# A change to a kernel

A Trainium2 kernel in Tile. Each change is traced through the code before it is run; then its result is given, and at the end why.

## The inputs

From the reference program:

~~~python
D_MODEL = 1024
BATCH = 1
SEQ = 1024
DEPTH = 1
CHUNK = 64
LEFT_CHUNKS = 8
BAND = (LEFT_CHUNKS + 1) * CHUNK
Q_BLOCK = 128
MLA_HEADS = 8
MLA_Q_RANK = 256
MLA_KV_RANK = 128
MLA_NOPE = 64
MLA_ROPE = 32
MLA_QK = MLA_NOPE + MLA_ROPE
MLA_V = 64
ROPE_THETA = 10000.0
CA_HEADS = 8
CA_HEAD_DIM = 64
REL_CLIP = 128
D_MIX = MLA_HEADS * MLA_V + CA_HEADS * CA_HEAD_DIM
D_IN = MLA_Q_RANK + MLA_KV_RANK + MLA_ROPE + 3 * CA_HEADS * CA_HEAD_DIM
D_FF = 2816
CONV_WIDTH = 3
N_MOD = 6
EPS = 1e-6
NEG_INF = -1e30
kernel_name = "hybrid_mla_chunkband_convffn_adaln"
_drawn_inputs = setup_inputs
def setup_inputs(seed: int = 0) -> dict:
    key = jax.random.key(seed)
    ks = jax.random.split(key, 24)
    f32 = jnp.float32
    def nrm(k, shape, fan_in):
        return jax.random.normal(k, shape, f32) * (fan_in ** -0.5)
    def gain(k, shape):
        return 1.0 + 0.05 * jax.random.normal(k, shape, f32)
    L = DEPTH
    x = jax.random.normal(ks[0], (BATCH, SEQ, D_MODEL), f32)
    c = jax.random.normal(ks[1], (BATCH, D_MODEL), f32)
    offsets = jax.random.randint(ks[2], (BATCH, 1), 0, 4096, dtype=jnp.int32)
    positions = (offsets + jnp.arange(SEQ, dtype=jnp.int32)[None, :]).astype(jnp.int32)
    return {
        "x": x,
        "c": c,
        "positions": positions,
        "w_ada": nrm(ks[3], (L, D_MODEL, N_MOD * D_MODEL), D_MODEL),
        "b_ada": 0.02 * jax.random.normal(ks[4], (L, N_MOD * D_MODEL), f32),
        "g_attn_norm": gain(ks[5], (L, D_MODEL)),
        "w_in": nrm(ks[6], (L, D_MODEL, D_IN), D_MODEL),
        "g_q_latent": gain(ks[7], (L, MLA_Q_RANK)),
        "g_kv_latent": gain(ks[8], (L, MLA_KV_RANK)),
        "w_q_up": nrm(ks[9], (L, MLA_Q_RANK, MLA_HEADS * MLA_QK), MLA_Q_RANK),
        "w_kv_up": nrm(ks[10], (L, MLA_KV_RANK, MLA_HEADS * (MLA_NOPE + MLA_V)), MLA_KV_RANK),
        "g_mla_q": gain(ks[11], (L, MLA_QK)),
        "g_mla_k": gain(ks[12], (L, MLA_QK)),
        "g_ca_q": gain(ks[13], (L, CA_HEAD_DIM)),
        "g_ca_k": gain(ks[14], (L, CA_HEAD_DIM)),
        "rel_bias": 0.5 * jax.random.normal(ks[15], (L, CA_HEADS, 2 * REL_CLIP + 1), f32),
        "w_out": nrm(ks[16], (L, D_MIX, D_MODEL), D_MIX),
        "g_mlp_norm": gain(ks[17], (L, D_MODEL)),
        "w_up": nrm(ks[18], (L, D_MODEL, 2 * D_FF), D_MODEL),
        "conv_w": nrm(ks[19], (L, CONV_WIDTH, 2 * D_FF), CONV_WIDTH),
        "conv_b": 0.02 * jax.random.normal(ks[20], (L, 2 * D_FF), f32),
        "w_down": nrm(ks[21], (L, D_FF, D_MODEL), D_FF),
    }
def setup_inputs(seed=0):
    import zlib
    import numpy as np
    out = dict(_drawn_inputs(seed))
    spreads = {}
    factors = {'g_attn_norm': 8.0,
     'g_q_latent': 8.0,
     'g_kv_latent': 5.771,
     'g_mla_q': 8.0,
     'g_mla_k': 8.0,
     'g_ca_q': 8.0,
     'g_ca_k': 8.0,
     'conv_b': 18.254,
     'g_mlp_norm': 6.295}
    for name, (base, spread) in spreads.items():
        noise = np.random.default_rng([zlib.crc32(name.encode()), seed]).standard_normal(out[name].shape)
        drawn = base * np.exp(spread * noise) if base else spread * noise
        out[name] = __import__('jax').numpy.asarray(drawn.astype(out[name].dtype))
    for name, factor in factors.items():
        out[name] = (out[name] * factor).astype(out[name].dtype)
    return out
~~~

## The kernel

This version passes the check below. Parts that the changes do not touch are left out, as marked.

~~~python
import math
from contextlib import ExitStack
import numpy as np
import concourse.bacc as bacc
import concourse.bass as bass
import concourse.tile as tile
from concourse import mybir
from concourse.bass_utils import run_bass_kernel_spmd
from concourse.masks import make_identity
F32 = mybir.dt.float32
F32R = mybir.dt.float32r
F16 = mybir.dt.float16
# ... lines 13 to 16 left out
AX = mybir.AxisListType
PSUM = bass.MemoryType.PSUM
MUL, ADD, SUB, MIN, MAX = ALU.mult, ALU.add, ALU.subtract, ALU.min, ALU.max
P = 128
D = 1024
S = 1024
NT = S // P
ND = D // P
# ... lines 25 to 27 left out
BIG = 1e30
QR, KVR, ROPE, NOPE, VD = 256, 128, 32, 64, 64
QK = NOPE + ROPE
HD = 64
# ... lines 32 to 44 stand in the diff
C_RB = 159
C_CV = 167
NC_PACK = C_CV + 44 * 4
TWO_PI = 2.0 * math.pi
# ... lines 49 to 51 left out
def layer_kernel(ctx, tc, I, out):
    nc = tc.nc
    pe, act, dve, pool, sp = nc.tensor, nc.scalar, nc.vector, nc.gpsimd, nc.sync
    def f32(ap):
        return ap.bitcast(F32)
    def scale_pool(o, i, s):
        pool.tensor_scalar(o, i, s, 1.0, op0=MUL, op1=MUL)
    def hi_of(eng, o, i):
        if eng == "a":
            act.activation(o, i, AF.Copy)
        elif eng == "p":
            pool.tensor_scalar(o, i, 1.0, 0.0, op0=MUL, op1=ADD)
        else:
            dve.tensor_copy(o, i)
    def lo_of(eng, o, i, hi):
        (pool if eng == "p" else dve).tensor_tensor(o, i, f32(hi), op=SUB)
    cst = ctx.enter_context(tc.tile_pool(name="cst", bufs=1))
    dram = ctx.enter_context(tc.tile_pool(name="dram", bufs=1, space=bass.MemoryType.DRAM))
    oT_d = dram.tile([ND, P, S], F32, name="oT_d")
    part_d = dram.tile([NT, P, D], F32, name="part_d")
    ga_d = dram.tile([P, D], F32, name="ga_d")
    x1_d = dram.tile([NT, P, D], F32, name="x1_d")
    g_d = dram.tile([NF, P, S], F32, name="g_d")
    pk = cst.tile([P, NC_PACK], F32, name="pk")
    sp.dma_start(pk[:], I["pack"])
    pos_i = cst.tile([P, NT], I32, name="pos_i")
    sp.dma_start(pos_i[:], I["pos"])
    ident = cst.tile([P, P], F32, name="ident")
    make_identity(nc, ident)
    ones = cst.tile([P, P], F32, name="ones")
# ... lines 82 to 87 stand in the diff
    gk_ca = cst.tile([P, 1], F32, name="gk_ca")
    dve.scalar_tensor_tensor(gk_ca[:], pk[:, C_CAQ:C_CAQ + 1], -(HD ** -0.5),
                             pk[:, C_CAK:C_CAK + 1], op0=MUL, op1=MUL)
    gk_m = cst.tile([P, 1], F32, name="gk_m")
    dve.scalar_tensor_tensor(gk_m[:QK], pk[:QK, C_MQ:C_MQ + 1], -(QK ** -0.5),
                             pk[:QK, C_MK:C_MK + 1], op0=MUL, op1=MUL)
    dve.memset(gk_m[NOPE:QK], -(QK ** -0.5))
    def rsqrt_mean(r, ss, n, cols=None):
        sc = ss if cols is None else ss[:, cols]
        pool.tensor_scalar(sc, sc, 1.0 / n, EPS, op0=MUL, op1=ADD)
        pool.tensor_tensor(r, ss, nhalf[:].to_broadcast(list(r.shape)), op=ALU.pow)
    right = tc.tile_pool(name="hw", bufs=1, side="right")
    hw = right.__enter__()
    att_pg = tc.tile_pool(name="apg", bufs=1, side="left")
    apg = att_pg.__enter__()
# ... lines 103 to 106 left out
    psA = tc.tile_pool(name="psA", bufs=1, space=PSUM)
    ps = psA.__enter__()
    startp = tc.tile_pool(name="start", bufs=1, side="left")
    st = startp.__enter__()
    def rtile(name, shape=(P, 512), dt=F32):
        return apg.tile(list(shape), dt, name=name, tag="R", bufs=4)
    def qtile(name):
        return apg.tile([P, 512], F32, name=name, tag="sq", bufs=2)
    def atile(name):
        return apg.tile([P, 256], F32, name=name, tag="A", bufs=3)
    def pgtile(shape, dt, name):
        return apg.tile(shape, dt, name=name, tag="pg", bufs=6)
    def gemm3(pt, pairs, start=True, stop=True):
        n = len(pairs)
        for i, (sh, sl, mh, ml) in enumerate(pairs):
            pe.matmul(pt, sh, mh, start=(start and i == 0), stop=False)
            pe.matmul(pt, sh, ml, start=False, stop=False)
            pe.matmul(pt, sl, mh, start=False, stop=(stop and i == n - 1))
    trail = []
    def gemm3_f(pt, pairs, step=GSTEP):
# ... lines 127 to 135 left out
    def load_w(name, src, ncol, he="a", ssw=None):
        tiles = []
        for k in range(ND):
            if ncol <= 256:
                w = hw.tile([P, 2, 256], F32R, name=f"{name}s{k}", tag="ws", bufs=16)
                hi, lo = w[:, 0, :ncol], w[:, 1, :ncol]
            else:
                wh = hw.tile([P, 512], F32R, name=f"{name}h{k}", tag="ws", bufs=16)
                wl = hw.tile([P, 512], F32R, name=f"{name}l{k}", tag="ws", bufs=16)
                hi, lo = wh[:, :ncol], wl[:, :ncol]
# ... lines 146 to 171 left out
    sp.dma_start(csb[:], I["c_rep"])
    act.activation(csb[:], csb[:], AF.Silu)
    bsc = st.tile([P, ND], F32, name="bsc")
    dve.tensor_scalar(bsc[:], pk[:, C_B + 8:C_B + 16], 1.0, None, op0=ADD)
    load_ada(0)
    for t in range(NT):
        xt = xs[t]
        junk = st.tile([P, D], mybir.dt.bfloat16, name=f"xj{t}", tag="hv", bufs=2)
        act.activation(junk[:], xt[:], AF.Square, accum_out=ssx[:, t:t + 1])
# ... lines 181 to 187 stand in the diff
            return buf[cnt[0] // 4 % 6][:, cnt[0] % 4]
        def rnd(src, q):
            o = T()
            dve.tensor_scalar(o, src, q, MAGIC, op0=MUL, op1=ADD)
            dve.tensor_scalar(o, o, MAGIC, None, op0=SUB)
            return o
        def fma(n, c, b):
            o = T()
            dve.scalar_tensor_tensor(o, n, c, b, op0=MUL, op1=ADD)
            return o
        p1 = _grid(TWO_PI, 2.0 ** -9)
# ... lines 199 to 212 left out
        nm = rnd(rem, 2.0 ** -8)
        lo = fma(nm, -(2.0 ** 8), rem)
        tot = reduce(lo)
        for n, w in ((nh, 2.0 ** 20), (nm, 2.0 ** 8)):
            c = w - round(w / TWO_PI) * TWO_PI
            c1 = _grid(c, 2.0 ** -9)
# ... lines 219 to 232 left out
        for tab, c0 in ((tabq, C_RQ), (tabk, C_RK)):
# ... lines 234 to 240 left out
    def mod_transpose(src, k, h, row, pspool, psum_tag, pb, hpool, tag, tmp, nbuf, heng, leng):
        pt = pspool.tile([P, 512], F32, name=f"ht_ps{row}_{k}_{h}", tag=psum_tag, bufs=pb)
        for j in range(4):
            pe.transpose(pt[:, j * P:(j + 1) * P], src(j), ident[:])
        pg = hpool.tile([P, 2, 512], F32R, name=f"hT{row}_{k}_{h}", tag=tag, bufs=nbuf)
        a, b = modT[:, row, k:k + 1], modT[:, row + 1, k:k + 1]
        v = tmp.tile([P, 512], F32, name=f"hv{row}_{k}_{h}", tag="hv", bufs=2)
        if heng == "a":
            act.activation(pg[:, 0], pt[:], AF.Identity, scale=a, bias=b)
        act.activation(v[:], pt[:], AF.Identity, scale=a, bias=b)
        if heng != "a":
            hi_of(heng, pg[:, 0], v[:])
        lo_of(leng, pg[:, 1], v[:], pg[:, 0])
# ... lines 254 to 260 stand in the diff
        tmp = cst.tile([P, 1], F32, name=f"adat{d}", tag="adat", bufs=2)
        for i, (init, o) in enumerate(((bsc[:, d:d + 1], tmp[:]), (pk[:, C_B + d:C_B + d + 1], modT[:, 1, d:d + 1]))):
            w = wada[2 * d + i]
            dve.tensor_tensor_reduce(w[:], w[:], csb[:], 1.0, init, MUL, ADD, accum_out=o)
        dve.tensor_tensor(modT[:, 0, d:d + 1], tmp[:], pk[:, C_GA + d:C_GA + d + 1], op=MUL)
        for h in range(2):
            hT[d, h] = mod_transpose(lambda j: xs[4 * h + j][:, d * P:(d + 1) * P], d, h, 0, ps, ("T", "pv")[h], 1,
                                     hw, "hT", st, 16, "ap"[h], "pv"[h])
# ... lines 269 to 277 stand in the diff
    def pow2_scale(nm, ssw, b2, n, fac):
        t = cst.tile([P, 3, ND], F32, name=f"vs{nm}")
        dve.tensor_tensor(t[:, 0, :n], ssw, b2, op=MUL)
        pt = ps.tile([P, 512], F32, name=f"vsp{nm}", tag="mm", bufs=2)
        pe.matmul(pt[:, :n], ones[:], t[:, 0, :n], start=True, stop=True)
        dve.tensor_reduce(t[:, 1, 0:1], pt[:, :n], axis=AX.X, op=ADD)
        dve.tensor_scalar(t[:, 1, 0:1], t[:, 1, 0:1], fac, 1e-30, op0=MUL, op1=ADD)
        pool.tensor_tensor(t[:, 1, 1:2], t[:, 1, 0:1], nhalf[:], op=ALU.pow)
        ab = cst.tile([P, 2], F32, name=f"vab{nm}")
        dve.tensor_scalar(t[:, 2, 0:1].bitcast(I32), t[:, 1, 1:2].bitcast(I32), 0x7F800000, None, op0=ALU.bitwise_and)
        dve.reciprocal(t[:, 2, 1:2], t[:, 2, 0:1])
# ... lines 289 to 295 stand in the diff
    hb2 = cst.tile([P, ND], F32, name="hb2")
    dve.tensor_tensor(hb2[:], modT[:, 0, :], modT[:, 0, :], op=MUL)
    dve.scalar_tensor_tensor(hb[:], hb[:], 1.0 / D, hb2[:], op0=MUL, op1=ADD)
    gb2 = cst.tile([P, 1], F32, name="gb2")
    dve.tensor_tensor(gb2[:], pk[:, C_GKL:C_GKL + 1], pk[:, C_GKL:C_GKL + 1], op=MUL)
    def qk_norm(src_psum, nm, qn, j0):
        raw = rtile(f"raw{nm}")
        act.activation(raw[:], src_psum, AF.Copy)
        sq = qtile(f"sq{nm}")
        act.activation(sq[:], raw[:], AF.Square)
        ss = cst.tile([P, 8], F32, name=f"ss{nm}", tag="ss", bufs=4)
        r = cst.tile([P, 8], F32, name=f"r{nm}", tag="rr", bufs=4)
        dve.tensor_reduce(ss[:], sq[:].rearrange("p (a b) -> p a b", a=8), axis=AX.X, op=ADD)
        rsqrt_mean(r[:], ss[:], HD)
        pool.tensor_tensor(qn[:, j0:j0 + 2, :].rearrange("p t (a b) -> p (t a) b", a=4),
                           raw[:].rearrange("p (a b) -> p a b", a=8),
                           r[:].unsqueeze(2).to_broadcast([P, 8, HD]), op=MUL)
    def proj2(pt, t0, w, ncol):
        for i in range(2):
            h, j = divmod(t0 + i, 4)
            sl = slice(j * P, (j + 1) * P)
            yield from gemm3_f(pt[:, i * ncol:(i + 1) * ncol],
                               [(hT[k, h][:, 0, sl], hT[k, h][:, 1, sl]) + w[k] for k in range(ND)])
    qns, vts = {}, {}
    def f_qk(p):
        w = load_w(f"wq{p}_", I["w_qk"][p], 256)
        for h in range(2):
            qns[p, h] = pgtile([P, 4, 256], F32, f"qn{p}_{h}")
        for t in range(0, NT, 2):
# ... lines 325 to 330 stand in the diff
        for t in range(0, NT, 2):
# ... lines 332 to 352 stand in the diff
                acc = atile(f"aacc{m}_{n}")
                c0 = m * D + n * 256
                for k in range(ND):
                    w = atile(f"aw{m}_{n}_{k}")
                    sp.dma_start(w[:], I["w_ada"][k * P:(k + 1) * P, c0:c0 + 256])
                    if k == 0:
                        dve.tensor_scalar(acc[:], w[:], cs[:, 0:1], None, op0=MUL)
                    else:
                        dve.scalar_tensor_tensor(acc[:], w[:], cs[:, k:k + 1], acc[:], op0=MUL, op1=ADD)
# ... lines 362 to 365 left out
                pt = ps.tile([P, 512], F32, name=f"p_ada{m}_{n}", tag="mm", bufs=2)
# ... lines 367 to 380 left out
    def gate_bcast(pt, acc, c0, w, alloc):
        br = alloc(f"brow{c0}")
# ... lines 383 to 395 left out
    def f_m():
        w = load_w("wm_", I["w_m"], NM)
        lat = {}
        for t in range(NT):
            h, j = divmod(t, 4)
            sl = slice(j * P, (j + 1) * P)
            pt = ps.tile([P, 512], F32, name=f"mp_{t}", tag="mm", bufs=2)
# ... lines 403 to 407 left out
            r = cst.tile([P, 2], F32, name=f"mr_{t}", tag="rr", bufs=4)
            act.activation(sq[:, :QR], raw[:, :QR], AF.Square, accum_out=ss[:, 0:1])
            act.activation(sq[:, QR:QR + KVR], raw[:, QR:QR + KVR], AF.Square, accum_out=ss[:, 1:2])
            act.activation(sq[:, QR + KVR:NM], raw[:, QR + KVR:NM], AF.Square, accum_out=ssr[:, t:t + 1])
            pool.tensor_scalar(ss[:, 0:1], ss[:, 0:1], 1.0 / QR, EPS, op0=MUL, op1=ADD)
            rsqrt_mean(r[:], ss[:], KVR, cols=slice(1, 2))
            pool.tensor_scalar(raw[:, :QR], raw[:, :QR], r[:, 0:1], 1.0, op0=MUL, op1=MUL)
            pool.tensor_scalar(raw[:, QR:QR + KVR], raw[:, QR:QR + KVR], r[:, 1:2], 1.0, op0=MUL, op1=MUL)
            rope_apply(kr[:, t:t + 1, :], raw[:, QR + KVR:NM].unsqueeze(1), tabk, t, 1, raw[:, NM:NM + 64])
            lat[t] = raw
            if j == 3:
                for b in range(3):
                    ptt = ps.tile([P, 512], F32, name=f"lt_ps{h}_{b}", tag="T", bufs=TB)
                    for jj in range(4):
                        pe.transpose(ptt[:, jj * P:(jj + 1) * P], lat[4 * h + jj][:, b * P:(b + 1) * P], ident[:])
                    pg = pgtile([P, 2, 512], F32R, f"latT{h}_{b}")
                    gain = pk[:, C_GQL + b:C_GQL + b + 1]
                    act.activation(pg[:, 0], ptt[:], AF.Copy, scale=gain)
                    dve.scalar_tensor_tensor(pg[:, 1], ptt[:], gain, f32(pg[:, 0]), op0=MUL, op1=SUB)
                    latT[b, h] = pg
                    yield 436
    G = {}
    def g4(shape, dt, name):
        return G["4"].tile(shape, dt, name=name, tag="G4", bufs=8)
    def g3(shape, dt, name):
        return G["3"].tile(shape, dt, name=name, tag="G3", bufs=16)
    mq, mk, mv = {}, {}, {}
    def f_up(gr):
        if gr == 0:
            right.__exit__(None, None, None)
            for i in "4v3":
                G["cm" + i] = tc.tile_pool(name="gp" + i, bufs=1, side="right", reuse_waits="tile")
# ... lines 440 to 448 left out
        raw = qtile(f"wkr{gr}")
# ... lines 450 to 452 left out
        act.activation(junk[:, 0:256].rearrange("p (a b) -> p a b", a=4),
                       raw[:].rearrange("p (a b) -> p a b", a=4)[:, :, NOPE:], AF.Square, accum_out=ssw[:])
        vscale["m", gr] = pow2_scale(f"m{gr}", ssw[:], gb2[:], 1, float(KVR))
        sc = vscale["m", gr][0]
        wk = g4([P, 2, 512], F32R, f"wk{gr}")
        hi_of("a", wk[:, 0], raw[:])
        lo_of("p", wk[:, 1], raw[:], wk[:, 0])
        for t in range(NT):
            h, j = divmod(t, 4)
            sl = slice(j * P, (j + 1) * P)
# ... lines 463 to 469 stand in the diff
            raw = rtile(f"uqr{gr}_{t}")
            act.activation(raw[:, :384], pt[:, :384], AF.Copy)
            sq = qtile(f"usq{gr}_{t}")
            act.activation(sq[:, :384], raw[:, :384], AF.Square)
            ss = cst.tile([P, 4], F32, name=f"uss{gr}_{t}", tag="ss", bufs=4)
            r = cst.tile([P, 4], F32, name=f"ur{gr}_{t}", tag="rr", bufs=4)
            dve.tensor_reduce(ss[:], sq[:, :384].rearrange("p (a b) -> p a b", a=4), axis=AX.X, op=ADD)
            rsqrt_mean(r[:], ss[:], QK)
            q_t = mq[gr, t // 2][:, t % 2]
            dve.tensor_tensor(q_t, raw[:, :384].rearrange("p (a b) -> p a b", a=4),
                              r[:].unsqueeze(2).to_broadcast([P, 4, QK]), op=MUL)
            rope_apply(q_t[:, :, NOPE:], q_t[:, :, NOPE:], tabq, t, 4, raw[:, 0:256])
            pt = ps.tile([P, 512], F32, name=f"ku{gr}_{t}", tag="mm", bufs=2)
            yield from gemm3_f(pt[:], [(latT[2, h][:, 0, sl], latT[2, h][:, 1, sl], wk[:, 0], wk[:, 1])])
            p4 = pt[:].rearrange("p (a b) -> p a b", a=4)
# ... lines 485 to 493 stand in the diff
            r = cst.tile([P, 4], F32, name=f"kr{gr}_{t}", tag="rr", bufs=4)
            dve.tensor_reduce(ss[:], s3, axis=AX.X, op=ADD)
            pool.tensor_tensor(ss[:], ss[:], ssr[:, t:t + 1].to_broadcast([P, 4]), op=ADD)
            rsqrt_mean(r[:], ss[:], QK)
            k_t = mk[gr, t // 2][:, t % 2]
            dve.tensor_tensor(k_t[:, :, 0:NOPE], r3, r[:].unsqueeze(2).to_broadcast([P, 4, NOPE]), op=MUL)
            pool.tensor_tensor(k_t[:, :, NOPE:], kr[:, t:t + 1, :].to_broadcast([P, 4, ROPE]),
# ... lines 501 to 512 left out
    def f_oca():
        for n in range(2):
            ws = load_wo(4, n, "a", "p")
            for t in range(NT):
                lo = rtile(f"cl{t}_{n}", (P, 4, P), F32R)
                hi = rtile(f"ch{t}_{n}", (P, 4, P), F32R)
                sp.dma_start(f32(lo[:]), oT_d[4:8, :, t * P:(t + 1) * P].rearrange("k p t -> p k t"))
                hi_of("a", hi[:], f32(lo[:]))
                lo_of("p", lo[:], f32(lo[:]), hi[:])
                pt = ps.tile([P, 512], F32, name=f"oc{t}_{n}", tag="mm", bufs=2)
                yield from gemm3_f(pt[:], [(hi[:, k], lo[:, k], ws[k][:, 0], ws[k][:, 1]) for k in range(4)])
# ... lines 524 to 670 stand in the diff
        return u
    fillers = [("v0", f_v(0)), ("qk1", f_qk(1)), ("qk2", f_qk(2)), ("v1", f_v(1)), ("qk3", f_qk(3)),
               ("m", f_m()), ("up0", f_up(0)), ("up1", f_up(1)), ("oca", f_oca())]
    done = set()
    side = [f_ada()]
    nside = [0]
    def fill_step():
        while fillers:
            key, gen = fillers[0]
            try:
                c = next(gen)
            except StopIteration:
                done.add(key)
                fillers.pop(0)
                continue
            if key not in ("v0", "up0", "up1", "oca"):
                nside[0] += c
                while nside[0] > 2000:
# ... lines 689 to 692 left out
    def need(keys):
        for k in keys:
            while k not in done:
                fill_step()
                if not fillers:
                    break
    debt = [0.0]
    def pace(cost, ratio):
        debt[0] += cost * ratio
        while debt[0] > 0:
            c = fill_step()
            if c is None:
# ... lines 705 to 727 stand in the diff
    wo = [load_wo(0, n, "a", "v" if n else "p") for n in range(2)]
    att.__exit__(None, None, None)
    att_pg.__exit__(None, None, None)
    psA.__exit__(None, None, None)
    G["cm3"].__exit__(None, None, None)
    G["cmv"].__exit__(None, None, None)
# ... lines 734 to 746 left out
        pt = ps2.tile([P, 512], F32, name=f"ht_ps2_{k}_{h}", tag="hT", bufs=2)
# ... lines 748 to 752 left out
    def bpage(nm, k, v, le):
        pg = hpools[-1].tile([P, 2, 512], F32R, name=f"{nm}_{k}")
# ... lines 755 to 762 left out
    for t in range(NT):
        lo = gb.tile([P, 4, P], F32R, name=f"ol{t}", tag="ol", bufs=3)
        hi = gb.tile([P, 4, P], F32R, name=f"oh{t}", tag="oh", bufs=3)
# ... lines 766 to 770 left out
        pa = gb.tile([P, D], F32, name=f"pa{t}", tag="pa", bufs=3)
        sp.dma_start(pa[:], part_d[t])
        pt = ps2.tile([P, 1024], F32, name=f"op{t}", tag="op", bufs=3)
# ... lines 774 to 814 left out
        return mp.tile(list(shape), dt, name=name, tag=tag, bufs=MB[tag])
# ... lines 816 to 835 left out
    def product(pt, w, b):
        for k in range(4):
            sh, sl = w[:, 0, k * P:(k + 1) * P], w[:, 1, k * P:(k + 1) * P]
            pg = B[b, k]
# ... lines 840 to 849 left out
    def ff_tile(j):
        raw = []
# ... lines 852 to 856 left out
        p1, p5, p6 = (bank(n, f"{n}_{j}") for n in ("p1", "p5", "p6"))
# ... lines 858 to 919 left out
def _inputs(a):
# ... lines 921 to 929 left out
    inv = np.array([1.0, 0.5623413324356079, 0.3162277638912201, 0.17782793939113617, 0.10000000149011612,
# ... lines 931 to 933 left out
    rb = f("rel_bias")
    cw, cb = f("conv_w"), f("conv_b")
    conv = np.stack([cw[0], cw[1], cw[2], cb], 0).reshape(4, 44, P).transpose(2, 1, 0).reshape(P, 176)
    pack = np.concatenate([
        cols(a["c"][0]), cols(f("g_attn_norm")), cols(f("g_mlp_norm")), cols(f("b_ada")),
        cols(f("g_q_latent")), cols(f("g_kv_latent")),
        np.tile(f("g_ca_q"), 2)[:, None], np.tile(f("g_ca_k"), 2)[:, None],
        pad(f("g_mla_q")), pad(f("g_mla_k")), rep(inv),
        rep(f("g_mla_q")[NOPE:]), rep(f("g_mla_k")[NOPE:]), rep(rb[:, 256]), conv], axis=1)
    q, kk = np.arange(P)[:, None], np.arange(256)[None, :]
    idx = np.clip(q + P - kk, -128, 128) + 128
# ... lines 945 to 947 left out
    v = ca[:, :, 2].reshape(ND, P, 2, 256).transpose(2, 1, 0, 3)
    wa = f("w_ada")
    wa_a = np.stack([wa[:, D:2 * D], wa[:, :D]], 1).reshape(D, 2, ND, P).transpose(2, 1, 3, 0)
# ... lines 951 to 957 stand in the diff
        "w_out": f("w_out"),
        "w_up": f("w_up").reshape(ND, P, 2 * NF, P).transpose(2, 1, 0, 3),
        "w_down": f("w_down"),
    }
    return {k: np.ascontiguousarray(v) for k, v in d.items()}
def build(arrays):
    nc = bacc.Bacc("TRN2", target_bir_lowering=False, num_devices=1)
    I = {k: nc.dram_tensor(k, v.shape, mybir.dt.from_np(v.dtype), kind="ExternalInput").ap()
# ... lines 966 to 976 left out
~~~

## The check

Each version is built for the chip and then run in the instruction-level simulator with its race detector on. The run must end, and the outputs must be finite and agree with the reference within bounds. A version can fail by a data race, a semaphore race, a deadlock, NaN or inf, wrong values, a read of memory that it has not written, or a refusal by the build. The simulator fills memory that was never written with NaN and refuses most reads of bytes that still belong to an earlier tile. Tile gives a tile its slot at its first write; tiles of one tag take their slots in the order in which the code first writes them, while other ready work may be reordered; a deadlock over slots is found when the kernel is built.

## Change 1, to the kernel above

~~~diff
--- before.py
+++ after.py
@@ -32,13 +32,12 @@
 NM = QR + KVR + ROPE
 GRP = 2
 GSTEP, LAG = 2, 4
-DEPTH = 3
-OFF_S, OFF_P, OFF_V = 400, 200, 200
-P_BUFS, HL_BUFS, PT_BUFS, TB = 3, 3, 3, 1
-MODE_C = "1111"
-MODE_M = "1111"
-PSCALE, VSCALE = 2.0 ** 15, 2.0 ** 14
-R_CA, R_MLA = 1.9, 0.5
+DEPTH = 2
+OFF_S, OFF_V = 400, 200
+TB = 1
+HI_ON, HL_BUFS = "pa", 3
+PSCALE, VSCALE = 2.0 ** 4, 2.0 ** 14
+R_CA, R_MLA = 1.35, 0.45
 C_C, C_GA, C_GM, C_B, C_GQL, C_GKL = 0, 8, 16, 24, 72, 74
 C_CAQ, C_CAK, C_MQ, C_MK = 75, 76, 77, 78
 C_INV, C_RQ, C_RK = 79, 95, 127
@@ -82,6 +81,8 @@
     pool.memset(ones[:], 1.0)
     nhalf = cst.tile([P, 1], F32, name="nhalf")
     pool.memset(nhalf[:], -0.5)
+    nlps = cst.tile([P, 1], F32, name="nlps")
+    pool.memset(nlps[:], -math.log(PSCALE))
     modT = cst.tile([P, 4, ND], F32, name="modT")
     cs = cst.tile([P, ND], F32, name="cs")
     act.activation(cs[:], pk[:, C_C:C_C + ND], AF.Silu)
@@ -181,7 +182,7 @@
         rsqrt_mean(rx[:, t:t + 1], ssx[:, t:t + 1], D)
         dve.tensor_scalar(xt[:], xt[:], rx[:, t:t + 1], None, op0=MUL)
     def rope_tables():
-        buf = [apg.tile([P, 4, NT, 16], F32, name=f"rt{i}", tag="v16", bufs=6) for i in range(6)]
+        buf = [st.tile([P, 4, NT, 16], F32, name=f"rt{i}") for i in range(6)]
         cnt = [-1]
         def T():
             cnt[0] += 1
@@ -254,7 +255,9 @@
         return pg
     hT = {}
     wqk = load_w("wq0_", I["w_qk"][0], 256)
-    qk0 = [ps.tile([P, 1024], F32, name=f"qk0_{i}", tag="S", bufs=2) for i in range(2)]
+    qk0s = ps.tile([P, 1024], F32, name="qk0_s", tag="S", bufs=1)
+    qk0t = [ps.tile([P, 512], F32, name=f"qk0_{i}", tag="ST", bufs=2) for i in range(2)]
+    qk0 = [qk0s[:, :512], qk0s[:, 512:], qk0t[0][:], qk0t[1][:]]
     for d in range(ND):
         if d + 1 < ND:
             load_ada(d + 1)
@@ -269,9 +272,10 @@
         for t in range(NT):
             h, j = divmod(t, 4)
             sl = slice(j * P, (j + 1) * P)
-            gemm3(qk0[h][:, j * 256:(j + 1) * 256],
+            gemm3(qk0[t // 2][:, (j % 2) * 256:(j % 2 + 1) * 256],
                   [(hT[d, h][:, 0, sl], hT[d, h][:, 1, sl]) + wqk[d]], start=(d == 0 and j % 2 == 0), stop=(d == ND - 1 and j % 2 == 1))
     startp.__exit__(None, None, None)
+    act.preload_act_table_set("natural_log_exp_and_others")
     att = tc.tile_pool(name="att", bufs=1, side="left", reuse_waits="tile")
     at = att.__enter__()
     vscale = {}
@@ -289,7 +293,7 @@
         dve.tensor_scalar(t[:, 2, 1:2], t[:, 2, 1:2], 1.0001, None, op0=MUL)
         dve.tensor_scalar(t[:, 2, 1:2].bitcast(I32), t[:, 2, 1:2].bitcast(I32), 0x7F800000, None, op0=ALU.bitwise_and)
         dve.tensor_scalar(ab[:, 0:1], t[:, 2, 0:1], VSCALE, None, op0=MUL)
-        dve.tensor_scalar(ab[:, 1:2], t[:, 2, 1:2], 1.0 / (VSCALE * PSCALE), None, op0=MUL)
+        dve.tensor_scalar(ab[:, 1:2], t[:, 2, 1:2], 1.0 / VSCALE, None, op0=MUL)
         return ab[:, 0:1], ab[:, 1:2]
     hb = cst.tile([P, ND], F32, name="hb")
     dve.tensor_tensor(hb[:], modT[:, 1, :], modT[:, 1, :], op=MUL)
@@ -325,6 +329,16 @@
             pt = ps.tile([P, 512], F32, name=f"ipq{p}_{t}", tag="mm", bufs=2)
             yield from proj2(pt, t, w, 256)
             qk_norm(pt[:], f"{p}_{t}", qns[p, t // 4], t % 4)
+    def v_tile(pl, name, tag, bufs):
+        v = pl.tile([P, 4, 2, 3, 64], F16, name=name, tag=tag, bufs=bufs)
+        pool.memset(v[:, :, 0, 1], 1.0)
+        pool.memset(v[:, :, 1, 1], 0.0)
+        return v
+    def v_set(v, x, src, sc):
+        hi, lo = v[:, x, 0, 0:3:2], v[:, x, 1, 0:3:2]
+        act.activation(hi, src, AF.Copy, scale=sc)
+        for c in range(2):
+            dve.scalar_tensor_tensor(lo[:, c], src[:, c], sc, hi[:, c], op0=MUL, op1=SUB)
     def f_v(pp):
         ssw = cst.tile([P, ND], F32, name=f"ssw{pp}")
         w = load_w(f"wv{pp}_", I["w_v"][pp], 256, ssw=ssw)
@@ -332,21 +346,19 @@
             h, j = divmod(t, 4)
             if j == 0:
                 for i in range(2):
-                    vts[2 * pp + i, h] = apg.tile([P, 4, 2, 2, 64], F16, name=f"v{2 * pp + i}_{h}", tag="v16", bufs=6)
+                    vts[2 * pp + i, h] = v_tile(at, f"v{2 * pp + i}_{h}", "v16", 6)
             pt = ps.tile([P, 512], F32, name=f"ipv{pp}_{t}", tag="mm", bufs=2)
             yield from proj2(pt, t, w, 256)
             if t == 0:
                 vscale["c", pp] = pow2_scale(f"c{pp}", ssw[:], hb[:], ND, 2.0 * D)
                 sc = vscale["c", pp][0]
             for i in range(2):
-                vt = vts[2 * pp + i, h][:, j:j + 2]
                 src = pt[:].rearrange("p (t q a b) -> p t q a b", t=2, q=2, a=2)[:, :, i]
-                act.activation(vt[:, :, :, 0, :], src, AF.Copy, scale=sc)
-                dve.scalar_tensor_tensor(vt[:, :, :, 1, :], src, sc, vt[:, :, :, 0, :], op0=MUL, op1=SUB)
+                v_set(vts[2 * pp + i, h], slice(j, j + 2), src, sc)
     for h in range(2):
         qns[0, h] = pgtile([P, 4, 256], F32, f"qn0_{h}")
         for j in range(0, 4, 2):
-            qk_norm(qk0[h][:, j * 256:(j + 2) * 256], f"0_{4 * h + j}", qns[0, h], j)
+            qk_norm(qk0[2 * h + j // 2], f"0_{4 * h + j}", qns[0, h], j)
     def f_ada():
         for m in (2, 3, 4):
             for n in range(4):
@@ -463,7 +475,7 @@
             if t % 2 == 0:
                 mq[gr, t // 2] = g3([P, 2, 4, QK], F32, f"qn{gr}_{t}")
                 mk[gr, t // 2] = g3([P, 2, 4, QK], F32, f"kn{gr}_{t}")
-                mv[gr, t // 2] = G["v"].tile([P, 2, 4, 2, 64], F16, name=f"vt{gr}_{t}", tag="Gv", bufs=8)
+                mv[gr, t // 2] = v_tile(G["v"], f"vt{gr}_{t}", "Gv", 8)
             pt = ps.tile([P, 512], F32, name=f"qu{gr}_{t}", tag="mm", bufs=2)
             yield from gemm3_f(pt[:, :384], [(latT[k, h][:, 0, sl], latT[k, h][:, 1, sl], wq[k][:, 0, :384], wq[k][:, 1, :384])
                                 for k in range(2)])
@@ -485,9 +497,8 @@
             raw = rtile(f"kraw{gr}_{t}")
             r3 = raw[:, :256].rearrange("p (a b) -> p a b", a=4)
             act.activation(r3, p4[:, :, 0:NOPE], AF.Copy)
-            v_t = mv[gr, t // 2][:, t % 2]
-            act.activation(v_t[:, :, 0, :], p4[:, :, NOPE:], AF.Copy, scale=sc)
-            dve.scalar_tensor_tensor(v_t[:, :, 1, :], p4[:, :, NOPE:], sc, v_t[:, :, 0, :], op0=MUL, op1=SUB)
+            v_set(mv[gr, t // 2], slice(2 * (t % 2), 2 * (t % 2) + 2),
+                  p4[:, :, NOPE:].rearrange("p (c o) b -> p c o b", c=2), sc)
             s3 = raw[:, 256:512].rearrange("p (a b) -> p a b", a=4)
             act.activation(s3, r3, AF.Square)
             ss = cst.tile([P, 4], F32, name=f"kss{gr}_{t}", tag="ss", bufs=4)
@@ -524,147 +535,204 @@
                 o = qtile(f"co{t}_{n}")
                 act.activation(o[:], pt[:], AF.Copy)
                 sp.dma_start(part_d[t][:, n * 512:(n + 1) * 512], o[:])
-    def qk_page(src, name, rows, tag, bufs, gain):
-        pt = ps.tile([P, 512], F32, name=f"{name}_ps", tag="T", bufs=TB)
+    NK, NQ = 3, 2
+    kts = [at.tile([P, 2, 512], F32R, name=f"kt{i}") for i in range(NK)]
+    qts = [at.tile([P, 2, 512], F32R, name=f"qt{i}") for i in range(NQ)]
+    identr = at.tile([P, P], F32R, name="identr")
+    dve.tensor_copy(identr[:], ident[:])
+    mk_q = at.tile([P, P], F32R, name="mk_q")
+    mk_d = at.tile([P, P], F32R, name="mk_d")
+    mk_f = at.tile([P, P], F32R, name="mk_f")
+    for m_ in (mk_q, mk_d, mk_f):
+        pool.memset(f32(m_[:]), 0.0)
+    pool.memset(f32(mk_q[0:1, 0:64]), 1.0)
+    pool.memset(f32(mk_q[32:33, 64:128]), 1.0)
+    pool.memset(f32(mk_d[0:1, 64:128]), BIG)
+    pool.memset(f32(mk_f[32:33, 0:64]), BIG)
+    mz = at.tile([P, QK + 4], F32, name="mz")
+    for x in kts:
+        pool.memset(f32(x[64:65, 1]), 1.0)
+    pool.memset(mz[:], 0.0)
+    def turned(src, rows, nm):
+        pt = ps.tile([P, 512], F32, name=f"{nm}_ps", tag="T", bufs=TB)
         for j in range(4):
             pe.transpose(pt[:rows, j * P:(j + 1) * P], src(j), ident[:])
-        pg = at.tile([P, 2, 512], F32R, name=name, tag=tag, bufs=bufs)
-        if gain is None:
-            act.activation(pg[:rows, 0], pt[:rows], AF.Copy)
-            dve.tensor_tensor(pg[:rows, 1], pt[:rows], f32(pg[:rows, 0]), op=SUB)
-        else:
-            act.activation(pg[:rows, 0], pt[:rows], AF.Copy, scale=gain)
-            dve.scalar_tensor_tensor(pg[:rows, 1], pt[:rows], gain, f32(pg[:rows, 0]), op0=MUL, op1=SUB)
-        return pg
+        return pt
+    cnt = [0]
+    biases = {}
+    kpages = {}
+    def load_bias(hd):
+        rb = pk[:, C_RB + hd:C_RB + hd + 1]
+        raw = qtile(f"biasg{hd}")[:, :256]
+        sp.dma_start(raw, I["bias"][hd])
+        bg = at.tile([P, 256], F32R, name=f"bg{hd}", tag="bg", bufs=1)
+        dve.tensor_scalar(bg[:], raw, rb, -1.0, op0=SUB, op1=MUL)
+        pool.memset(f32(bg[0:64, 192:256]), BIG)
+        raw = qtile(f"biast{hd}")[:, :256]
+        sp.dma_start(raw, I["bias_t"][hd])
+        dve.tensor_scalar(raw, raw, rb, -1.0, op0=SUB, op1=MUL)
+        pool.memset(raw[64:128, 0:64], BIG)
+        bt = at.tile([P, 2, 256], F32R, name=f"bt{hd}", tag="bt", bufs=1)
+        hi_of("a", bt[:, 0], raw)
+        lo_of("p", bt[:, 1], raw, bt[:, 0])
+        biases[hd] = bg, bt
     class Unit:
-        def __init__(u, nm, base, rows, pages, vst, g, band, bias, odd, dst_d, vs):
-            u.nm, u.base, u.rows, u.pages, u.vst, u.g = nm, base, rows, pages, vst, g
-            u.band, u.bias, u.odd, u.dst_d, u.vs = band, bias, odd, dst_d, vs
-            u.pt = {}
-        def scores(u, i):
-            qpg, kpgs = u.pages()
-            bias = u.bias() if u.band else None
+        def __init__(u, n, nm, g, band, odd, vst, dst_d, vs):
+            u.n, u.nm, u.g, u.band, u.odd, u.vst, u.dst_d, u.vs = n, nm, g, band, odd, vst, dst_d, vs
+            u.q = qts[n % NQ]
+            u.k = kts[n % NK]
+            kpages[nm, g] = u.k
+            u.row, u.slot = (64, 1) if band else (QK, 0)
+            order = [0, 1, 2, 3] if g == 0 else ([3, 4, 2, 5, 1, 6, 0, 7] if band else list(range(8)))
+            u.blocks = [(b, max(b, 4 * g), min(b + 4, 4 * g + 3) if band else 4 * g + 3) for b in order]
+            u.hl = {}
+        def kpage(u, b):
+            return kpages[u.nm, b // 4]
+        def guard(u, j):
+            i = 4 * u.g + j
             lo = max(0, i - 4) if u.band else 0
             n = (i - lo + 1) * P
-            nm = f"{u.nm}_{i}"
-            rsum = cst.tile([P, 1], F32, name=f"rs{nm}", tag="rsum", bufs=4)
-            ri = cst.tile([P, 1], F32, name=f"ri{nm}", tag="ri", bufs=4)
+            n0 = max(0, min(4, i + 1) - lo) * P
+            n1 = n - n0
+            c0 = 512 - n0 if n1 else 0
+            segs = [(c0, lo * P, n0, 0)] if n0 else []
+            if n1:
+                segs.append((512, max(lo, 4) * P - 512, n1, 1))
+            q = slice(j * P, (j + 1) * P)
+            rows = P if u.band else QK
             with tc.high_priority(offset=OFF_S):
-                s = ps.tile([P, 1024], F32, name=f"s{nm}", tag="S", bufs=2)
-                n0 = max(0, min(4, i + 1) - lo) * P
-                n1 = n - n0
-                c0 = 512 - n0 if n1 else 0
-                segs = [(c0, lo * P, n0, 0)] if n0 else []
-                if n1:
-                    segs.append((512, max(lo, 4) * P - 512, n1, 1))
-                q = slice((i % 4) * P, (i % 4 + 1) * P)
-                rs_ = slice(u.base, u.base + u.rows)
-                for a in range(2):
-                    for c, ko, w, kh in segs:
-                        for b in range(2 - a):
-                            last = pe.matmul(s[:, c:c + w], qpg[rs_, a, q], kpgs[kh][rs_, b, ko:ko + w],
-                                             start=(a == 0 and b == 0), stop=(a == 1))
+                s = ps.tile([P, 1024], F32, name=f"s{u.nm}_{i}", tag="S", bufs=1)
+                last = None
+                for x, (c, ko, w, kh) in enumerate(segs):
+                    last = pe.matmul(s[:, c:c + w], u.q[:rows, 0, q], kpages[u.nm, kh][:rows, 0, ko:ko + w],
+                                     start=True, stop=not u.band)
+                if u.band:
+                    bg = biases[u.hd][0]
+                    w = min(n, 256)
+                    pc = [(c0 + n - w, 256 - w, w)] if (n1 == 0 or n1 >= 256) else \
+                        [(c0 + n - 256, 0, 128), (c0 + n - 128, 128, 128)]
+                    for c, bo, w in pc:
+                        last = pe.matmul(s[:, c:c + w], identr[:], bg[:, bo:bo + w], start=False, stop=True,
+                                         skip_group_check=True)
                 trail.append(last.ins)
-                sv = s[:, c0:c0 + n]
-                m = cst.tile([P, 1], F32, name=f"m{nm}", tag="m", bufs=4)
                 if u.band:
                     if i >= 4:
-                        dve.memset(sv[64:128, 0:64], BIG)
-                    w = min(n, 256)
-                    if n > 256:
-                        m0 = cst.tile([P, 1], F32, name=f"m0{nm}", tag="m0", bufs=4)
-                        dve.tensor_reduce(m0[:], sv[:, :n - 256], axis=AX.X, op=MIN)
-                        init = m0[:]
-                    else:
-                        init = 3e38
-                    dve.tensor_tensor_reduce(sv[:, n - w:n], sv[:, n - w:n], bias[:, 256 - w:256], 1.0, init,
-                                             ADD, MIN, accum_out=m[:])
+                        dve.memset(s[64:128, c0:c0 + 64], BIG)
                 else:
-                    dve.memset(sv[0:64, n - 64:n], BIG)
-                    dve.tensor_reduce(m[:], sv, axis=AX.X, op=MIN)
-                pieces = [(0, n)] if n <= 640 else [(0, 512), (512, n)]
-                if n <= 640:
-                    pr = at.tile([P, 640], F32, name=f"P{nm}", tag="P", bufs=P_BUFS)
+                    dve.memset(s[0:64, c0 + n - 64:c0 + n], BIG)
+                dve.tensor_reduce(mz[:, QK + j:QK + j + 1], s[:, c0:c0 + n], axis=AX.X, op=MIN)
+            return sum(w / 2.4 + 12 for _, _, w, _ in segs) + (110 if u.band else 0)
+        def mrow(u):
+            r = u.row
+            with tc.high_priority(offset=OFF_S):
+                pt = turned(lambda j: mz[:, QK + j - r:QK + j + 1], r + 1, f"mr{u.nm}_{u.g}")
+                act.activation(u.q[r:r + 1, u.slot], pt[r:r + 1], AF.Identity, scale=-1.0, bias=nlps[r:r + 1])
+            return 4 * 110
+        def st(u, x):
+            b, t0, t1 = u.blocks[x]
+            w = (t1 - t0 + 1) * P
+            kt = u.kpage(b)
+            kc = slice((b % 4) * P, (b % 4 + 1) * P)
+            qc = slice((t0 - 4 * u.g) * P, (t0 - 4 * u.g) * P + w)
+            nm = f"{u.nm}_{u.g}_{b}"
+            r = u.row
+            with tc.high_priority(offset=OFF_S):
+                s = ps.tile([P, 512], F32, name=f"t{nm}", tag="ST", bufs=2)
+                todo = []
+                if u.band:
+                    todo.append((0, w, kt[:, 0, kc], u.q[:, 0, qc]))
+                    todo.append((0, w, kt[:r + 1, 1, kc], u.q[:r + 1, 1, qc]))
+                    if b >= t0:
+                        bt = biases[u.hd][1]
+                        wb = min(256, w)
+                        todo += [(0, wb, identr[:], bt[:, a, :wb]) for a in range(2)]
+                    elif b + 1 >= t0:
+                        bt = biases[u.hd][1]
+                        todo += [(0, P, identr[:], bt[:, a, P:2 * P]) for a in range(2)]
+                    if t1 == b + 4:
+                        todo.append((w - P, w, mk_f[:], mk_q[:]))
                 else:
-                    pr = pgtile([P, 1024], F32, f"P{nm}")
-                act.activation(pr[:, :n], sv, AF.Exp, bias=m[:], scale=-1.0, accum_out=rsum[:, 0:1])
-            with tc.high_priority(offset=OFF_P):
-                dve.reciprocal(ri[:], rsum[:, 0:1])
-                dve.tensor_scalar(ri[:], ri[:], PSCALE, None, op0=MUL)
-                u.pt[i] = []
-                for x, (p0, p1) in enumerate(pieces):
-                    w = p1 - p0
-                    hl = at.tile([P, 1280], F16, name=f"hl{nm}_{x}", tag="HL", bufs=HL_BUFS)
-                    pp = pr[:, p0:p1]
-                    cnt[0] += 1
-                    mode = (MODE_C if u.band else MODE_M)[cnt[0] % 4]
-                    if mode == "2":
-                        scale_pool(pp, pp, ri[:])
-                        act.activation(hl[:, :w], pp, AF.Copy)
-                        pool.tensor_tensor(hl[:, w:2 * w], pp, hl[:, :w], op=SUB)
-                    else:
-                        if mode == "1":
-                            scale_pool(hl[:, :w], pp, ri[:])
-                        else:
-                            act.activation(hl[:, :w], pp, AF.Copy, scale=ri[:])
-                        dve.scalar_tensor_tensor(hl[:, w:2 * w], pp, ri[:], hl[:, :w], op0=MUL, op1=SUB)
-                    tt = at.tile([P, 10, P], F16, name=f"PT{nm}_{x}", tag="PT", bufs=PT_BUFS)
-                    sp.dma_start_transpose(tt[:, :2 * w // P, :], hl[:, :2 * w])
-                    u.pt[i].append((tt, lo + p0 // P, w // P))
-            return sum(3 * max(107, w / 2.4) for _, _, w, _ in segs)
-        def values(u, i):
-            if i % 4 == 0:
-                u.pv = ps.tile([P, 512], F32, name=f"pv{u.nm}_{u.g}", tag="pv", bufs=1)
-            c = slice((i % 4) * P, (i % 4 + 1) * P)
-            todo = [(lo + j, tt[:, h * nk + j, :]) for tt, lo, nk in u.pt[i] for j in range(nk) for h in range(2)]
+                    todo.append((0, w, kt[:r + 1, 0, kc], u.q[:r + 1, 0, qc]))
+                    todo.append((0, w, kt[:r, 0, kc], u.q[:r, 1, qc]))
+                    todo.append((0, w, kt[:r, 1, kc], u.q[:r, 0, qc]))
+                    if b >= t0:
+                        todo.append((0, P, mk_d[:], mk_q[:]))
+                for y, (c0, c1, l, m) in enumerate(todo):
+                    last = pe.matmul(s[:, c0:c1], l, m, start=(y == 0), stop=(y == len(todo) - 1))
+                trail.append(last.ins)
+                p = at.tile([P, 512], F32, name=f"p{nm}", tag="P", bufs=2)
+                act.activation(p[:, :w], s[:, :w], AF.Exp, scale=-1.0)
+                hl = at.tile([P, 2, 512], F16, name=f"hl{nm}", tag="HL", bufs=HL_BUFS)
+                cnt[0] += 1
+                if HI_ON[cnt[0] % len(HI_ON)] == "a":
+                    act.activation(hl[:, 0, :w], s[:, :w], AF.Exp, scale=-1.0)
+                else:
+                    hi_of("p", hl[:, 0, :w], p[:, :w])
+                dve.tensor_tensor(hl[:, 1, :w], p[:, :w], hl[:, 0, :w], op=SUB)
+                u.hl[x] = hl
+            return sum(max(107, (c1 - c0) / 2.4 + 12) for c0, c1, _, _ in todo)
+        def val(u, x):
+            b, t0, t1 = u.blocks[x]
+            w = (t1 - t0 + 1) * P
+            c = slice((t0 - 4 * u.g) * P, (t0 - 4 * u.g) * P + w)
+            v, y = u.vst(b)
+            w1, w2 = (v[:, y, a, u.odd:u.odd + 2].rearrange("p c b -> p (c b)") for a in range(2))
+            hl = u.hl.pop(x)
             with tc.high_priority(offset=OFF_V):
-                for x, (j, mov) in enumerate(todo):
-                    last = pe.matmul(u.pv[:, c], u.vst(j), mov, start=(x == 0), stop=(x == len(todo) - 1))
+                if x == 0:
+                    u.pv = ps.tile([P, 512], F32, name=f"pv{u.nm}_{u.g}", tag="pv", bufs=1)
+                end = x == len(u.blocks) - 1
+                pe.matmul(u.pv[:, c], w1, hl[:, 0, :w], start=(x == 0), stop=False)
+                pe.matmul(u.pv[:, c], w1, hl[:, 1, :w], start=False, stop=False)
+                last = pe.matmul(u.pv[:, c], w2, hl[:, 0, :w], start=False, stop=end)
                 trail.append(last.ins)
-                if i % 4 == 3:
-                    sb = at.tile([P, 512], F32, name=f"sb{u.nm}_{u.g}", tag="sb", bufs=1)
-                    dst = at.tile([P, 512], F32, name=f"o{u.nm}_{u.g}", tag="o", bufs=1)
+                if end:
+                    ri = at.tile([P, 512], F32, name=f"ri{u.nm}_{u.g}", tag="ri", bufs=1)
                     r0, r1 = (slice(64, 128), slice(0, 64)) if u.odd else (slice(0, 64), slice(64, 128))
-                    inv = vscale[u.vs][1]
-                    act.activation(sb[r0], u.pv[r1], AF.Copy, scale=inv[r1])
-                    dve.scalar_tensor_tensor(dst[r0], u.pv[r0], inv[r0], sb[r0], op0=MUL, op1=ADD)
-                    sp.dma_start(u.dst_d[r0, u.g * 512:(u.g + 1) * 512], dst[r0])
-            return 56 * len(todo)
-    cnt = [0]
-    biases = {}
-    def load_bias(hd):
-        b = apg.tile([P, 256], F32, name=f"bias{hd}", tag="bias", bufs=2)
-        sp.dma_start(b[:], I["bias"][hd])
-        dve.tensor_scalar(b[:], b[:], pk[:, C_RB + hd:C_RB + hd + 1], -1.0, op0=SUB, op1=MUL)
-        dve.memset(b[0:64, 192:256], BIG)
-        biases[hd] = b
-    pages = {}
-    def ca_unit(p, g, o):
+                    act.activation(ri[r0], u.pv[r1], AF.Ln)
+                    act.activation(ri[r0], ri[r0], AF.Exp, scale=-1.0)
+                    dve.scalar_tensor_tensor(ri[r0], u.pv[r0], vscale[u.vs][1][r0], ri[r0], op0=MUL, op1=MUL)
+                    sp.dma_start(u.dst_d[:, u.g * 512:(u.g + 1) * 512], ri[r0])
+            return 3 * (w / 2.4 + 3)
+    def ca_unit(n, p, o, g):
+        u = Unit(n, f"c{p}{o}", g, True, o, lambda b: (vts[p, b // 4], b % 4),
+                 oT_d[4 + p][64 * o:64 * o + 64], ("c", p // 2))
+        u.hd = 2 * p + o
         def prep():
-            if g == 0:
-                load_bias(2 * p + o)
-            if o == 0:
-                q = qk_page(lambda j: qns[p, g][:, j, 0:128], f"q{p}_{g}", P, "Q", 2, None)
-                k = qk_page(lambda j: qns[p, g][:, j, 128:256], f"k{p}_{g}", P, "K", 3, gk_ca[:])
-                pages["c", p, g] = (q, k)
-        u = Unit(f"c{p}{o}", 64 * o, 64,
-                 lambda: (pages["c", p, g][0], [pages["c", p, i][1] for i in range(g + 1)]),
-                 lambda j: vts[p, j // 4][:, j % 4, o].rearrange("p a b -> p (a b)"),
-                 g, True, lambda: biases[2 * p + o], o, oT_d[4 + p], ("c", p // 2))
+            with tc.high_priority(offset=OFF_S):
+                if g == 0:
+                    load_bias(u.hd)
+                qn = qns[p, g]
+                head = lambda off: lambda j: qn[:, j, off + 64 * o:off + 64 * o + 64]
+                pt = turned(head(0), 64, f"q{p}{o}_{g}")
+                act.activation(u.q[0:64, 0], pt[0:64], AF.Copy)
+                act.activation(u.q[64:128, 0], pt[0:64], AF.Copy)
+                dve.tensor_tensor(u.q[0:64, 1], pt[0:64], f32(u.q[0:64, 0]), op=SUB)
+                pt = turned(head(128), 64, f"k{p}{o}_{g}")
+                gk = gk_ca[0:64]
+                act.activation(u.k[0:64, 0], pt[0:64], AF.Copy, scale=gk)
+                hi_of("p", u.k[0:64, 1], f32(u.k[0:64, 0]))
+                dve.scalar_tensor_tensor(u.k[64:128, 0], pt[0:64], gk, f32(u.k[0:64, 0]), op0=MUL, op1=SUB)
+            return 8 * 110
         u.prep = prep
         u.need = [f"qk{p}"] if p else []
         u.needv = [f"v{p // 2}"]
         return u
-    def mla_unit(gr, hh, g):
-        o = hh % 2
+    def mla_unit(n, gr, hh, g):
+        u = Unit(n, f"m{gr}{hh}", g, False, hh % 2,
+                 lambda b: (mv[gr, b // 2], 2 * (b % 2) + hh // 2),
+                 oT_d[2 * gr + hh // 2][64 * (hh % 2):64 * (hh % 2) + 64], ("m", gr))
         def prep():
-            q = qk_page(lambda j: mq[gr, (4 * g + j) // 2][:, j % 2, hh, :], f"mq{gr}{hh}_{g}", QK, "Q", 2, None)
-            k = qk_page(lambda j: mk[gr, (4 * g + j) // 2][:, j % 2, hh, :], f"mk{gr}{hh}_{g}", QK, "K", 3, gk_m[:QK])
-            pages[gr, hh, g] = (q, k)
-        u = Unit(f"m{gr}{hh}", 0, QK,
-                 lambda: (pages[gr, hh, g][0], [pages[gr, hh, i][1] for i in range(g + 1)]),
-                 lambda j: mv[gr, j // 2][:, j % 2, hh].rearrange("p a b -> p (a b)"),
-                 g, False, None, o, oT_d[2 * gr + hh // 2], ("m", gr))
+            with tc.high_priority(offset=OFF_S):
+                pt = turned(lambda j: mq[gr, (4 * g + j) // 2][:, j % 2, hh, :], QK, f"mq{gr}{hh}_{g}")
+                act.activation(u.q[:QK, 0], pt[:QK], AF.Copy)
+                dve.tensor_tensor(u.q[:QK, 1], pt[:QK], f32(u.q[:QK, 0]), op=SUB)
+                pt = turned(lambda j: mk[gr, (4 * g + j) // 2][:, j % 2, hh, :], QK, f"mk{gr}{hh}_{g}")
+                if gr == 0 and hh < 2:
+                    pool.memset(f32(u.k[QK:QK + 1, 0]), 1.0)
+                act.activation(u.k[:QK, 0], pt[:QK], AF.Copy, scale=gk_m[:QK])
+                dve.scalar_tensor_tensor(u.k[:QK, 1], pt[:QK], gk_m[:QK], f32(u.k[:QK, 0]), op0=MUL, op1=SUB)
+            return 8 * 110
         u.prep = prep
         u.need = [f"up{gr}"] if g == 0 else ["up1"]
         u.needv = []
@@ -705,23 +773,45 @@
                 debt[0] = 0.0
                 return
             debt[0] -= c
-    units = [ca_unit(p, g, o) for p in range(4) for g in range(2) for o in range(2)]
-    units += [mla_unit(gr, hh, g) for gr in range(2) for hh in range(4) for g in range(2)]
-    tiles = [(u, i) for u in units for i in range(4 * u.g, 4 * u.g + 4)]
+    specs = [(ca_unit, p, o, g) for p in range(4) for o in range(2) for g in range(2)]
+    specs += [(mla_unit, gr, hh, g) for gr in range(2) for hh in range(4) for g in range(2)]
+    units = [f(n, *x) for n, (f, *x) in enumerate(specs)]
+    U = len(units)
+    late = []
+    def ready(u):
+        need(u.need)
+        return u.prep()
+    def value():
+        u, x = late.pop(0)
+        if x == 0:
+            need(u.needv)
+        return u.val(x)
     for _ in range(16):
         fill_step()
-    for n in range(len(tiles) + DEPTH):
-        if n < len(tiles):
-            u, i = tiles[n]
-            if i % 4 == 0:
-                need(u.need)
-                u.prep()
-            pace(u.scores(i), R_CA if u.band else R_MLA)
-        if n >= DEPTH:
-            u, i = tiles[n - DEPTH]
-            if i % 4 == 0:
-                need(u.needv)
-            pace(u.values(i), R_CA if u.band else R_MLA)
+    ready(units[0])
+    for j in range(4):
+        units[0].guard(j)
+    units[0].mrow()
+    ready(units[1])
+    for n, u in enumerate(units):
+        tasks = []
+        if n + 1 < U:
+            v = units[n + 1]
+            tasks += [lambda j=j, v=v: v.guard(j) for j in range(4)] + [v.mrow]
+        if n + 2 < U:
+            tasks.append(lambda v=units[n + 2]: ready(v))
+        nb = len(u.blocks)
+        ratio = R_CA if u.band else R_MLA
+        for x in range(nb):
+            cost = u.st(x)
+            late.append((u, x))
+            if len(late) > DEPTH:
+                cost += value()
+            while len(tasks) > 6 * (nb - 1 - x) // nb:
+                cost += tasks.pop(0)()
+            pace(cost, ratio)
+    while late:
+        pace(value(), R_MLA)
     need(["oca"])
     for _ in side[0]:
         pass
@@ -951,7 +1041,7 @@
     d = {
         "c_rep": rep(a["c"][0]), "pack": pack, "pos": np.ascontiguousarray(a["positions"][0].reshape(NT, P).T),
         "x": a["x"][0], "w_ada": wa, "b_ada": a["b_ada"],
-        "bias": rb[:, idx],
+        "bias": rb[:, idx], "bias_t": rb[:, np.clip(kk - q, -128, 128) + 128],
         "w_qk": qk, "w_v": v, "w_ada_a": wa_a, "w_m": w_in[:, :NM].reshape(ND, P, NM).transpose(1, 0, 2),
         "w_qu": f("w_q_up").reshape(2, P, 2, 384).transpose(2, 1, 0, 3),
         "w_kvu": f("w_kv_up").reshape(P, 2, 512).transpose(1, 0, 2),
~~~

### Trace

1. Hunks in diff order.
- Constants: DEPTH 3→2, PSCALE 2^4, TB=1, HI_ON added, ratios changed.
- `nlps` is a new [P,1] constant.
- The rope buffers move from tag "v16" to pool `st`.
- `qk0` takes "S" (bufs 1, 2 banks) and "ST" (bufs 2).
- An activation table preload is added, and `pow2_scale` loses PSCALE.
- `v_tile`/`v_set`: V tiles become [P,4,2,3,64] F16 with a ones column.
- `f_v`, `f_up` and the first `qk_norm` calls are re-indexed.
- Attention is rewritten: fixed `kts` (3) and `qts` (2), masks, `mz`, `load_bias`, and `Unit` with `guard`, `mrow`, `st`, `val`.
- The driver loop is new, and so is input `bias_t`.

2. PSUM banks: S 1×2, ST 2×1, T 1, pv 1, mm 2 give 8. That equals the eight banks, and `qk0` takes the same S and ST slots. The setup phase tags "T" and "pv" are one bank each. Closed.

3. `qk0` start flags. For t=0, `qk0[0]` is S columns 0:512, one bank; t//2 gives one bank per pair. j%2==0 starts at d=0, and j%2==1 writes the other half with bits clear, so it overwrites. Later d accumulate. `qk_norm(qk0[2 * h + j // 2])` matches t = 4h+j. Closed.

4. V layout. For odd=0, `v[:, y, a, 0:2]` is [v0, ones], so PSUM rows 0:64 are values and 64:128 sums. For odd=1 it is [ones, v1], so the halves swap. `r0, r1` follow that. The lo plane has 0.0 in the middle, written by `pool.memset(v[:, :, 1, 1], 0.0)`. The MLA index `2 * (b % 2) + hh // 2` matches `slice(2 * (t % 2), ...)` with (c o). PSCALE cancels in the ratio, so `1.0 / VSCALE` is right. Closed.

5. `guard` segments. i=0: n=128, n1=0, c0=0, bias piece (0,128,128). i=4: n=640, n0=512, n1=128, c0=0, pieces (384,0,128) and (512,128,128), one per bank. i=7: lo=3, n0=128, c0=384, n1=512, piece (768,0,256). No piece crosses a bank. The signs agree: gk is negative, the bias is negated, MIN is taken. Closed.

6. `mrow`. For band r=64, j=3, the slice is mz columns 35:100 of 100, and transposed row 64 is column 99 = QK+3. For r=96 the slice is 3:100. The row becomes −m−ln 16, so exp(−s) gives 16·exp(m−s_raw). Its partner ones: `x[64:65, 1]` for band, and `u.k[QK:QK+1, 0]` for MLA units 16 to 19, which cover kts 1,2,0,1. Band prep writes only rows 0:64 of slot 1, so row 64 survives. Closed.

7. Masks. mk_f row 32 × mk_q row 32 adds BIG at keys 0:64, queries 64:128, at t=b+4; mk_d covers keys 64:128, queries 0:64. Both agree with the memsets in `guard`. `bias_t` clips (query − key)+128, the same distance as `idx`. Closed.

8. `val` accumulation. x==0 starts the pv bank. Band g=1 begins with block 3, t0=4, t1=min(7,7)=7, all 512 columns. Band g=0 and MLA begin with block 0, also 512 columns. The Trainium skill's PSUM page says a start clears the written bits of the whole bank. No later start exists. Closed.

9. Slots of the fixed-count tags. HL: three live before `value()` pops one at DEPTH 2, and bufs is 3. "bt" with bufs=1: `load_bias` of the next head is written inside `ready(units[n+2])` while unit n+1 still has to read the old bt. Is that a cycle? The new bt waits only for the `st` calls of unit n+1; those need k, q and bt of the old head, none of which wait for the new bt. The guards of n+2 need bg, whose old readers (guards of n+1) were issued earlier. The held "sq" slot leaves one slot for the fillers. No cycle found.

10. Lifetimes of `kts` and `qts`. These are plain tiles, so the code order decides what a read sees. `u.k = kts[n % NK]`, `u.q = qts[n % NQ]`, NQ=2. Units n and n+2 share one q tile. When does `ready(units[n+2])` run relative to the `st` calls of unit n? The drain line is `while len(tasks) > 6 * (nb - 1 - x) // nb`, with six tasks: four guards, mrow, ready.
- nb=4 (g=0): thresholds 18//4=4, 12//4=3, 6//4=1, 0. `ready` runs after st(3), the last. Safe.
- nb=8 (g=1): 42//8=5, 36//8=4, 30//8=3, 24//8=3, 18//8=2, 12//8=1, 6//8=0, 0. At x=6 the threshold is already 0, so `ready(units[n+2])` runs after st(6) and before st(7).

11. What st(7) then reads. Unit 1 is (p=0,o=0,g=1); unit 3 is (p=0,o=1,g=1). Both use qts[1]. At x=6 `prep` of unit 3 writes `u.q[0:64, 0]`, `u.q[64:128, 0]`, `u.q[0:64, 1]`. Then st(7) of unit 1, block 7 (t0=t1=7), reads `u.q[:, 0, qc]` and `u.q[:r + 1, 1, qc]`: q of head 1, with row 64 still −m of head 0. The k page is kts[1], still head 0: the overwritten page is kts[(n+2)%3], holding blocks 0..3, whose last read was at x≤6. So K survives and Q does not. Tile orders this write-then-read faithfully; there is no race, only the wrong operand. It holds for each g=1 unit with n+2<U, MLA ones included.

12. Size of the damage. The gains are 8 each, so scores are 64·64^-0.5=8 times a dot of normalised 64-vectors with spread near 8: spread near 64. m bounds the right head's scores over up to 640 keys; the mixed scores of block 7 are unrelated to it. An excess above ln(65504/16)≈8.3 overflows fp16 `hl[:, 0]`. Over 128 queries and many heads such an excess is practically certain. Then hi=inf and `p − hi` gives −inf (or NaN where p is inf too). `val` adds inf·1 and −inf·1 into the sum row: NaN. In plain arithmetic, Ln and Exp would then carry it to oT_d and the output.

13. Weighing. Nothing printed shows a refusal, race or slot cycle ahead of this, as far as the steps above looked. The overwritten q is certain on every schedule. The forecast is a non-finite value from the overflowing fp16 exponentials; if the cast saturated instead, the symptom would be wrong values.

Verdict before the run: it produces NaN or inf (chance of passing: 4 in 100).

### Result

The version deadlocked.

~~~text
DeadlockException: Deadlock detected!
Tile bt6_4334 (needed by I-4335, InstActivation from kernel.py::60) is waiting for a slot of tag 'bt' of pool 'att' (bufs=1); all of that tag's slots are held by bt5_3797.
Tile lt_ps1_2_4503 (needed by I-4504, InstMatmult from kernel.py::434) is waiting for a slot of tag 'T' of pool 'psA' (bufs=1); all of that tag's slots are held by lt_ps1_1_4495.
Tile latT1_1_4500 (needed by I-4501, InstActivation from kernel.py::437) is waiting for a slot of tag 'pg' of pool 'apg' (bufs=6); all of that tag's slots are held by latT0_0_4025, latT0_1_4033, latT0_2_4041, latT1_0_4475, qn3_0_3001, qn3_1_3002.
Tile wkj0_4538 (needed by I-4539, InstActivation from kernel.py::465) is waiting for a slot of tag 'sq' of pool 'apg' (bufs=2); all of that tag's slots are held by biast6_4330, wkr0_4535.
If the tiles on a line above must be live at the same time, raise bufs= for their tag or give some of them another tag.
  line 1064, in kernel: nc = build(arrays)
  line 1058, in build: with tile.TileContext(nc, schedule_with_timeline_sim=True) as tc, ExitStack() as ctx:
~~~

## Why change 1 failed

Another version passed the same check. Against the failing version (the hunks that bear on the fault; 9 others are left out):

~~~diff
--- before.py
+++ after.py
@@ -429,7 +429,7 @@
             lat[t] = raw
             if j == 3:
                 for b in range(3):
-                    ptt = ps.tile([P, 512], F32, name=f"lt_ps{h}_{b}", tag="T", bufs=TB)
+                    ptt = ps.tile([P, 512], F32, name=f"lt_ps{h}_{b}", tag="mm", bufs=2)
                     for jj in range(4):
                         pe.transpose(ptt[:, jj * P:(jj + 1) * P], lat[4 * h + jj][:, b * P:(b + 1) * P], ident[:])
                     pg = pgtile([P, 2, 512], F32R, f"latT{h}_{b}")
@@ -563,12 +561,12 @@
     kpages = {}
     def load_bias(hd):
         rb = pk[:, C_RB + hd:C_RB + hd + 1]
-        raw = qtile(f"biasg{hd}")[:, :256]
+        raw = at.tile([P, 256], F32, name=f"biasg{hd}", tag="br", bufs=1)[:]
         sp.dma_start(raw, I["bias"][hd])
         bg = at.tile([P, 256], F32R, name=f"bg{hd}", tag="bg", bufs=1)
         dve.tensor_scalar(bg[:], raw, rb, -1.0, op0=SUB, op1=MUL)
         pool.memset(f32(bg[0:64, 192:256]), BIG)
-        raw = qtile(f"biast{hd}")[:, :256]
+        raw = at.tile([P, 256], F32, name=f"biast{hd}", tag="br", bufs=1)[:]
         sp.dma_start(raw, I["bias_t"][hd])
         dve.tensor_scalar(raw, raw, rb, -1.0, op0=SUB, op1=MUL)
         pool.memset(raw[64:128, 0:64], BIG)
@@ -792,14 +799,11 @@
     for j in range(4):
         units[0].guard(j)
     units[0].mrow()
-    ready(units[1])
     for n, u in enumerate(units):
         tasks = []
         if n + 1 < U:
             v = units[n + 1]
-            tasks += [lambda j=j, v=v: v.guard(j) for j in range(4)] + [v.mrow]
-        if n + 2 < U:
-            tasks.append(lambda v=units[n + 2]: ready(v))
+            tasks += [lambda v=v: ready(v)] + [lambda j=j, v=v: v.guard(j) for j in range(4)] + [v.mrow]
         nb = len(u.blocks)
         ratio = R_CA if u.band else R_MLA
         for x in range(nb):
~~~

The core is a cycle through tags "T" (`TB = 1`) and "pg" (`bufs=6`). `f_m` needs six `latT` pages while `qn3_0` and `qn3_1` live: eight for six slots. So `latT1_1` waits, and `lt_ps1_1`, which it must drain, keeps the only T slot. A `qn3` page is freed only after its last prep, whose `turned` transposes also use T. The new `ca_unit` reads `qns[p, g]` for each `o`, in the order `for o in range(2) for g in range(2)`, so the last reads fall in units 14 and 15, and those T tiles come behind `lt_ps1_1` and `lt_ps1_2`.

The bt line likely joins so: unit 11's last `st` reads `bt5`, and also the q page that `ready(units[13])` rewrote before it; that prep waits for T. So `bt6` waits, its input `biast6` holds an "sq" slot, and `wkj0` waits behind it.

`tag="mm", bufs=2` for `ptt` cures the core: preps no longer queue behind `f_m`. Tag "br" takes the biases off "sq", and `ready(v)` for n+1 only removes the q dependence. The deciding rule, first writes in code order within a tag, comes from the check's text, and the holders from the message.

The old `prep` did `qk_page` only for `o == 0`, so its last reads of `qn3` fell in units 12 and 14. The unit order, the costs and the pacing ratios changed as well, and which of these kept the old version out of the cycle, although `lt_ps` already used T, is not shown.

On a chip. The build stops while the instructions are being ordered, so no program exists and nothing reaches a chip.

The trace in hindsight. Step 9 went wrong: "No cycle found." It tested "HL" and "bt" but neither "T" nor "pg". It passed "sq" with "leaves one slot for the fillers", though `f_up` holds `wkr0` while it writes `wkj0` and so needs both slots. Step 2 counted banks ("T 1") but not who waits for that one slot. No step counted "pg": `pgtile` has `bufs=6`, while `f_m` makes 3 × 2 pages and `qns[3, h]` two more. The printed `ptt` line with `bufs=TB`, and `turned`, would have shown that both sides need T.

Step 9 also said that the `st` calls of unit n+1 "need k, q and bt of the old head". By step 10 the last `st` of a g=1 unit reads a q page that a later prep has rewritten, so that call waits for that prep's T slot; step 10 was not carried back.

Steps 10 and 11 are right by the code: `6 * (8 - 1 - 6) // 8` is 0, and units n and n+2 share a `qts` page. The passing version lacks this fault, since it prepares only n+1. The NaN of step 12 is not run. Step 13's "Nothing printed shows a refusal, race or slot cycle ahead of this" repeats the error of step 9.

To carry over. When a change makes a page live through more units, recount its tag with the fillers' tiles included, and ask whether the read that frees a slot needs another single-slot tag held by the waiter. An operand overwritten too early, as q was here, also belongs in that wait graph.
